# A change to a kernel

A Trainium2 kernel in raw Bass. Each change is traced through the code before it is run; then its result is given, and at the end why.

## The inputs

From the reference program:

~~~python
D_MODEL = 1024
BATCH = 1
SEQ = 128
DEPTH = 2
DEC_BATCH = 1
DEC_SEQ = 128
PAST_LEN = 128
GRID_W = 64
HD = 64
A_HEADS = 8
A_KV_HEADS = 2
A_GROUP = A_HEADS // A_KV_HEADS
WINDOW = 128
BLK = 128
B_HEADS = 4
B_HD = 64
C_HEADS = 8
C_NOPE = 64
C_ROPE = 32
C_V = 64
Q_LORA = 256
KV_LORA = 128
BRANCH_A = A_HEADS * HD
BRANCH_B = B_HEADS * 2 * B_HD
BRANCH_C = C_HEADS * C_V
IN_SPLITS = (A_HEADS * HD, A_KV_HEADS * HD, A_KV_HEADS * HD,
             B_HEADS * 2 * B_HD, B_HEADS * 2 * B_HD, B_HEADS * 2 * B_HD,
             Q_LORA, KV_LORA, C_ROPE, 3 * D_MODEL)
IN_COLS = sum(IN_SPLITS)
N_EXPERTS = 64
TOP_K = 6
N_GROUPS = 8
TOPK_GROUPS = 4
F_EXPERT = 256
F_SHARED = 256
ROUTED_SCALE = 2.5
QBLK = 128
ROPE_BASE = 10000.0
EPS = 1e-6
NEG = -1e30
kernel_name = "hybrid_diffusion_prefix_trunk_step"
~~~

The reference program's inputs, by name, type and shape:

~~~text
x_prompt: float32 [1, 128, 1024]
x_sample: float32 [1, 128, 1024]
cache_swa_k: float32 [1, 2, 128, 2, 64]
cache_swa_v: float32 [1, 2, 128, 2, 64]
cache_dif_k: float32 [1, 2, 128, 4, 2, 64]
cache_dif_v: float32 [1, 2, 128, 4, 128]
cache_mla_ckv: float32 [1, 2, 128, 128]
cache_mla_kpe: float32 [1, 2, 128, 32]
c: float32 [1, 1024]
c_ctx: float32 [1024]
w_mod: float32 [2, 1024, 6144]
b_mod: float32 [2, 6144]
norm_attn_pre: float32 [2, 1024]
norm_attn_post: float32 [2, 1024]
norm_ffn_pre: float32 [2, 1024]
norm_ffn_post: float32 [2, 1024]
w_in: float32 [2, 1024, 5792]
swa_sink: float32 [2, 8]
dif_lq1: float32 [2, 64]
dif_lk1: float32 [2, 64]
dif_lq2: float32 [2, 64]
dif_lk2: float32 [2, 64]
dif_subln: float32 [2, 128]
mla_q_norm: float32 [2, 256]
mla_w_uq: float32 [2, 256, 768]
mla_kv_norm: float32 [2, 128]
mla_w_ukv: float32 [2, 128, 1024]
w_branch_a: float32 [2, 512, 1024]
w_branch_b: float32 [2, 512, 1024]
w_branch_c: float32 [2, 512, 1024]
w_out: float32 [2, 1024, 1024]
router_w: float32 [2, 1024, 64]
router_bias: float32 [2, 64]
moe_w_gate: float32 [2, 64, 1024, 256]
moe_w_up: float32 [2, 64, 1024, 256]
moe_w_down: float32 [2, 64, 256, 1024]
shared_w_gate: float32 [2, 1024, 256]
shared_w_up: float32 [2, 1024, 256]
shared_w_down: float32 [2, 256, 1024]
~~~

## The kernel

This version passes the check below. Parts that the changes do not touch are left out, as marked.

~~~python
import math
from contextlib import ExitStack
import numpy as np
import concourse.bass as bass
from concourse import mybir
from concourse.bass import ds
F32 = mybir.dt.float32
I32 = mybir.dt.int32
U32 = mybir.dt.uint32
ALU = mybir.AluOpType
ACT = mybir.ActivationFunctionType
X = mybir.AxisListType.X
P = 128
D = 1024
KC = D // P
T = 256
DEPTH = 2
# ... lines 18 to 25 left out
N_EXPERTS, N_GROUPS, TOP_K, TOPK_GROUPS, F_EXPERT = 64, 8, 6, 4, 256
ROUTED_SCALE = 2.5
CAP = 64
ROUNDS_OF_8 = CAP // 8
HALF = D // 2
ROW = D + N_EXPERTS
PAIRS = N_EXPERTS // 2
XG = 3
# ... lines 34 to 38 left out
EXPERT_LOADS = 3 * N_EXPERTS
# ... lines 40 to 46 left out
SUMS = 8
ROOT_SCALE = -0.375
Z_JOBS, Z_QC, Z_KVC, Z_VD, Z_GL = 23, 7, 8, 9, 11
# ... lines 50 to 57 stand in the diff
    return job + 1 + (job >= 2) + (job >= Z_KVC)
def rope_tables(dim, rows, first):
    half = dim // 4
    inv = (np.float32(ROPE_BASE) ** (-np.arange(half, dtype=np.float32) / np.float32(half))).astype(np.float32)
    tok = np.arange(P)
    pos = np.stack([tok // GRID_W, tok % GRID_W]).astype(np.float32)
    cos, sin, swap = np.ones((P, P), np.float32), np.zeros((P, P), np.float32), np.zeros((P, P), np.float32)
    for r in range(first, rows):
        j = (r - first) % dim
        axis, i = j // (2 * half), j % (2 * half)
        angle = pos[axis] * inv[i % half]
        cos[r], sin[r] = np.cos(angle), np.sin(angle)
# ... lines 70 to 74 left out
CONSTS = ("ident", "ones", "cos_ab", "sin_ab", "swap_ab", "cos_c", "sin_c", "swap_c")
def constants():
    tables = [np.eye(P, dtype=np.float32), np.ones((P, P), np.float32)]
    tables += rope_tables(HD, P, 0)
# ... lines 79 to 84 stand in the diff
    with ExitStack() as ctx:
        def sb(name, shape, dt=F32):
            return ctx.enter_context(nc.sbuf_tensor(name, shape, dt))
        def sem(name):
            return ctx.enter_context(nc.semaphore(name))
# ... lines 90 to 99 stand in the diff
        parT = sb("parT", [P, PAR_ROWS])
        modT = sb("modT", [P, 48, 2])
        pre1 = sb("pre1", [P, KC, 2])
        pre2 = sb("pre2", [P, KC, 2])
        sums = sb("sums", [P, SUMS])
        roots = sb("roots", [P, SUMS, 3])
        sink = sb("sink", [P, A_HEADS])
        nsink = sb("nsink", [P, A_HEADS])
        rbias = sb("rbias", [P, N_EXPERTS])
        lamc = sb("lamc", [P, 2])
        lame = sb("lame", [P, 4])
        subl = sb("subl", [P, 1])
        condE = sb("condE", [P, KC, 2])
        negm = sb("negm", [P, 2, 4])
        psums = sb("psums", [P, 2, 4])
        sinke = sb("sinke", [P, 2, 4])
# ... lines 116 to 121 stand in the diff
        post_rows = nc.dram_tensor("post_rows", (2, 2, D), F32, kind="Internal").ap()
        table = nc.dram_tensor("h2_table", (T, ROW), F32, kind="Internal").ap()
        region = sb("region", [P, 23936])
        def view(at, *dims):
            n = math.prod(dims)
            v = region[:, at:at + n]
            if len(dims) == 2:
                return v.rearrange("p (a b) -> p a b", a=dims[0])
            if len(dims) == 3:
                return v.rearrange("p (a b c) -> p a b c", a=dims[0], b=dims[1])
            return v
# ... lines 133 to 167 left out
        rw = view(21760, KC, N_EXPERTS)
        postb = view(19456, 2, D)
        xn1 = view(8192, 2, D)
        xn2 = view(6144, 2, D)
        scaled = view(14336, 2, D)
        moe_scaled = view(6144, 2, D)
        h2x = view(3072, 2, ROW)
        xg = view(9216, XG, ROW)
        xe = view(12480, KC, P)
# ... lines 177 to 180 left out
        og = view(14528, D)
        hot = view(15552, T)
        keys = view(15808, T)[0:N_EXPERTS]
        lists = view(16064, CAP)[0:N_EXPERTS]
# ... lines 185 to 190 stand in the diff
        h2T = view(17408, KC, T)
        r_score, r_bias = view(2048, 2, N_EXPERTS), view(2176, 2, N_EXPERTS)
        r_top = view(2304, 2 * N_GROUPS, 8)
        r_gs, r_grep = view(2432, 2, 12), view(2456, 2, 12)
        r_g8, r_gm = view(2480, 2, 8), view(2496, 2, 8)
        r_mask, r_mrep = view(2512, 2, 66), view(2644, 2, 66)
# ... lines 197 to 200 left out
        ring_in = [sem(f"ring_in{i}") for i in range(RING_SLOTS)]
        ring_free = sem("ring_free")
        start_in, consts_in = sem("start_in"), sem("consts_in")
        params_in, weights_in, caches_in, lam_loaded, rw_in = (
            sem("params_in"), sem("weights_in"), sem("caches_in"), sem("lam_loaded"), sem("rw_in"))
        x_ready = sem("x_ready")
        start_tr, cond_exp, cond_ready = sem("start_tr"), sem("cond_exp"), sem("cond_ready")
        params_free, params_tr = sem("params_free"), sem("params_tr")
        mod_done, mod_staged, mod_tr, mod_read, mod_ready = (
            sem("mod_done"), sem("mod_staged"), sem("mod_tr"), sem("mod_read"), sem("mod_ready"))
        sq_ready, ssq_ready, ssq_read, lora_ready = (
            sem("sq_ready"), sem("ssq_ready"), sem("ssq_read"), sem("lora_ready"))
        x_in, post_in, post_sums, rows_out, postb_in = (
            sem("x_in"), sem("post_in"), sem("post_sums"), sem("rows_out"), sem("postb_in"))
        sum_done, xn_ready, xn_tr, h_act, h_dve = (
            sem("sum_done"), sem("xn_ready"), sem("xn_tr"), sem("h_act"), sem("h_dve"))
        z_done, z_ev = sem("z_done"), sem("z_ev")
        prep_done, prep_ev = sem("prep_done"), sem("prep_ev")
        sink_exp = sem("sink_exp")
        lam_dot, lam_exp = sem("lam_dot"), sem("lam_exp")
        scores_done, negm_ready, prob_exp, prob_ready, prob_tr, probT_ready, pv_done, o_ready = (
            sem("scores_done"), sem("negm_ready"), sem("prob_exp"), sem("prob_ready"), sem("prob_tr"),
            sem("probT_ready"), sem("pv_done"), sem("o_ready"))
        od_sum, od_scaled, od_tr, od_ready = sem("od_sum"), sem("od_scaled"), sem("od_tr"), sem("od_ready")
        branch_done, merged_ready = sem("branch_done"), sem("merged_ready")
        wout_done, x1_ready = sem("wout_done"), sem("x1_ready")
        parts_ready, logits_done = sem("parts_ready"), sem("logits_done")
        router_done, route_exp = sem("router_done"), sem("route_exp")
        htok_tr, htok_ready = sem("htok_tr"), sem("htok_ready")
        shid_tr, shid_ready = sem("shid_tr"), sem("shid_ready")
# ... lines 231 to 236 stand in the diff
            sem("xe_tr"), sem("xe_ready"), sem("gu_done"), sem("tanh_ready"), sem("hid_ready"), sem("hid_tr"),
            sem("hidT_ready"), sem("down_done"), sem("og_ready"), sem("hot_ready"))
        comb_done = [sem(f"comb_done{t}") for t in range(2)]
        vector_step = sem("vector_step")
        pass_step, expert_step, tail_step, start_step = (
            sem("pass_step"), sem("expert_step"), sem("tail_step"), sem("start_step"))
        state_out, taken = sem("state_out"), sem("taken")
        y_out = sem("y_out")
# ... lines 245 to 254 left out
        def apart(engine):
            engine.sem_inc(taken, 1)
# ... lines 257 to 288 left out
        def _(pool):
            crow = view(2048, D)
            pool.dma_start(const[:], a["consts"]).then_inc(consts_in, 16)
# ... lines 292 to 301 left out
            for l in range(DEPTH):
# ... lines 303 to 310 left out
                pool.dma_start(rbias[:], at_layer(a["router_bias"], l).broadcast_to([P, N_EXPERTS])).then_inc(params_in, 16)
# ... lines 312 to 337 left out
                apart(pool)
# ... lines 339 to 343 left out
                apart(pool)
                pool.dma_start(rw.rearrange("p k n -> p (k n)"), at_layer(a["w_router"], l).rearrange("o p n -> p (o n)")).then_inc(rw_in, 16)
                def load_post(which):
                    for t in range(2):
                        pool.dma_start(postb[:, t, :], post_rows[which, t:t + 1, :].broadcast_to([P, D])).then_inc(postb_in, 16)
                pool.wait_ge(rows_out, (l + 1) * MOD_BATCH * 16)
                apart(pool)
                load_post(0)
                pool.wait_ge(wout_done, l * 4 + 4)
                apart(pool)
                pool.memset(xg, 0.0).then_inc(xg_set, 1)
# ... lines 355 to 376 stand in the diff
                        pool.indirect_dma_start(xg[:, g % XG, :], None, table, bass.IndirectOffsetOnAxis(ap=row_i[:, g:g + 1], axis=0),
                                                bounds_check=T - 1, oob_is_err=False).then_inc(xg_in[g % XG], 16)
                pool.reg_add(passes, passes, npass)
            pool.wait_ge(state_out, DEPTH * 6 * 16)
            for t, name in enumerate(("y_prompt", "y_sample")):
                pool.wait_ge(x_ready, DEPTH * 2 + t + 1)
                apart(pool)
# ... lines 384 to 386 left out
        def _(pe):
            crow = view(2048, D)
            def transpose(out, in_, n=P):
                return pe.transpose(out, in_, ident[0:n, 0:n])
# ... lines 391 to 397 left out
            for l in range(DEPTH):
# ... lines 399 to 403 left out
                def normalised(call, t, src, bank, frees=0):
                    pe.wait_ge(xn_ready, l * 4 + (2 * call + t + 1))
                    for c in range(KC):
                        last = transpose(PS[:, bank + c // 4, (c % 4) * P:(c % 4 + 1) * P], src[:, t, c * P:(c + 1) * P])
                        if c == 0 and frees:
                            release(last, frees)
                        if c % 4 == 3:
                            last.then_inc(xn_tr, 1)
                def release(first, loads=1):
                    first.then_inc(ring_free, loads)
# ... lines 414 to 561 left out
                pe.matmul(PS[:, 7, 0:T], ones, sq_lora[:, 2, :], start=True, stop=True).then_inc(ssq_ready, 1)
# ... lines 563 to 718 left out
                def router(t):
                    if t:
                        pe.wait_ge(parts_ready, l * 2 + 1)
                    for k in range(KC):
                        tile_ready(t, k)
                        side = (k % 2) * N_EXPERTS
                        last = pe.matmul(PS[side:side + N_EXPERTS, 3, t * P:(t + 1) * P], rw[:, k, :], h2T[:, k, t * P:(t + 1) * P],
                                         start=(k < 2), stop=(k >= KC - 2), skip_group_check=True)
                    last.then_inc(router_done, 1)
                def logits(t):
                    pe.wait_ge(parts_ready, l * 2 + t + 1)
                    pe.matmul(PS[:, 1, t * N_EXPERTS:(t + 1) * N_EXPERTS], partials[:, t, :], stack, start=True, stop=True).then_inc(logits_done, 1)
                def token_rows(t, half):
# ... lines 732 to 746 stand in the diff
                        last = transpose(PS[:, 2 + t, f * P:(f + 1) * P], sh_rows[:, t, f * P:(f + 1) * P])
                    last.then_inc(shid_tr, 1)
                def shared_down(t):
# ... lines 750 to 752 left out
                    pe.wait_ge(htok_ready, l * 4 + 2 * t + 2)
                    for half in range(2):
                        for f in range(2):
                            last = pe.matmul(PS[:, 4 + 2 * t + half, :], shid[:, f, t * P:(t + 1) * P],
                                             down_slot(L_SH + 2)[:, f, half * HALF:(half + 1) * HALF],
                                             start=(f == 0), stop=(f == 1), skip_group_check=True)
                    return last
                normalised(1, 0, xn2, 0, frees=2)
                pe.wait_ge(rw_in, (l + 1) * 16)
# ... lines 762 to 782 stand in the diff
                pe.wait_ge(npass_ready, l + 1)
                apart(pe)
                npass = pe.value_load(npass_i[0:1, 0:1], min_val=1, max_val=4)
                with pe.Fori(0, npass) as p:
                    q = pe.snap(before_l + p)
                    base = pe.snap(rounds + ROUNDS + p * PASS_ROUNDS)
# ... lines 789 to 797 stand in the diff
                                    arrived(n, base)
                                w = ring[:, n % RING_SLOTS, :].rearrange("p (k c) -> p k c", k=4)
                                last = pe.matmul(PS[e * CAP:(e + 1) * CAP, 0, :], xe[:, k, e * CAP:(e + 1) * CAP], w[:, k % 4, :],
                                                 start=(k == 0), stop=(k == KC - 1), skip_group_check=True)
                                if e == 0 and (k == 4 or (k == 0 and g >= 1)):
                                    release(last, 2)
                        last.then_inc(gu_done, 1)
                    def transpose_hidden(g):
# ... lines 806 to 811 stand in the diff
                            arrived(6 * g + 4 + e, base)
                        pe.wait_ge(hidT_ready, pairs + (g + 1))
                        if g >= 1:
                            pe.wait_ge(og_ready, done + 2 * g)
                        for half in range(2):
                            for f in range(2):
                                for e in range(2):
                                    w = down_slot(6 * g + 4 + e)
                                    last = pe.matmul(PS[e * CAP:(e + 1) * CAP, 2 + half, :], hid[:, f, e * CAP:(e + 1) * CAP],
# ... lines 821 to 832 stand in the diff
                    def combine(g, t, frees=0):
                        if t == 0:
                            pe.wait_ge(hot_ready, pairs + (g + 1))
                        for half in range(2):
                            pe.wait_ge(og_ready, done + (2 * g + half + 1))
                            last = pe.matmul(PS[:, 4 + 2 * t + half, :], hot[:, t * P:(t + 1) * P], og[:, half * HALF:(half + 1) * HALF],
                                             start=False, stop=True, skip_group_check=True)
# ... lines 840 to 865 stand in the diff
                pe.reg_add(passes, passes, npass)
        @block.scalar
        def _(act):
            def bank(b):
                return PS[:, b, :]
# ... lines 871 to 876 left out
            for l in range(DEPTH):
# ... lines 878 to 897 left out
                def stage_mod(group):
                    act.wait_ge(mod_done, l * 3 + group + 1)
                    act.activation(mod_rows[:, group, :], bank((1, 5, 6)[group]), ACT.Copy).then_inc(mod_staged, 1)
# ... lines 901 to 903 left out
                for j in range(2):
                    act.activation(qA[:, 2 * j:2 * j + 2, :], halves(projected(j)), ACT.Copy).then_inc(z_ev, 1)
                b = projected(2)
                act.activation(kA[:, 0:T], b[:, 0:T], ACT.Copy).then_inc(z_ev, 1)
                act.activation(vA[:, 0:2, :], halves(b[:, T:2 * T]), ACT.Copy).then_inc(z_ev, 1)
                for j in (3, 4):
                    if j == 4:
                        stage_mod(1)
                    act.activation(qB[:, 2 * j - 6:2 * j - 4, :], halves(projected(j)), ACT.Copy).then_inc(z_ev, 1)
                for j in (5, 6):
                    act.activation(kB[:, 2 * j - 10:2 * j - 8, 0:T], halves(projected(j)), ACT.Copy).then_inc(z_ev, 1)
                act.wait_ge(lam_dot, l + 1)
                act.activation(lame[:, 0:2], lame[:, 2:4], ACT.Exp).then_inc(lam_exp, 1)
                act.activation(qcT, halves(projected(Z_QC)), ACT.Copy).then_inc(z_ev, 1)
                b = projected(Z_KVC)
                act.activation(kvcT, b[:, 0:T], ACT.Copy).then_inc(z_ev, 1)
                act.activation(kC[0:C_QK, 0, 0:T], b[0:C_QK, T:2 * T], ACT.Copy).then_inc(z_ev, 1)
# ... lines 921 to 924 left out
                for j in range(2):
                    act.activation(vB[:, 0:2, j * T:(j + 1) * T], halves(projected(Z_VD + j)), ACT.Copy).then_inc(z_ev, 1)
# ... lines 927 to 948 left out
                def copy_probT(u):
# ... lines 950 to 953 left out
                    act.activation(probT[:, u % 2, 0:n * P], PS[:, 6, 0:n * P], ACT.Copy).then_inc(probT_ready, 1)
# ... lines 955 to 971 left out
                for i in range(2):
                    act.wait_ge(od_tr, l * 2 + i + 1)
                    act.activation(qB[:, 2 * i:2 * i + 2, :], halves(bank(4 + i)), ACT.Copy, scale=subl[:, 0:1]).then_inc(od_ready, 1)
# ... lines 975 to 978 left out
                def residual_sums(t):
                    act.wait_ge(x1_ready, l * 2 + t + 1)
                    sum_of_squares(3 + 2 * t, xr[:, t, :], xn2[:, t, :])
                def take_partials(t):
                    act.wait_ge(router_done, l * 2 + t + 1)
                    act.activation(partials[:, t, :], PS[:, 3, t * P:(t + 1) * P], ACT.Copy).then_inc(parts_ready, 1)
                def take_rows(t, half):
                    act.wait_ge(htok_tr, l * 4 + 2 * t + half + 1)
                    act.activation(h2x[:, t, half * HALF:(half + 1) * HALF], bank(4 + 2 * t + half), ACT.Copy).then_inc(htok_ready, 1)
                def shared_gate(t):
                    act.wait_ge(shared_gu, l * 2 + t + 1)
                    act.activation(sh_th[:, t, :], PS[:, 2 + t, 0:T], ACT.Tanh, scale=0.5).then_inc(shared_tanh, 1)
                def take_shared(t):
                    act.wait_ge(shid_tr, l * 2 + t + 1)
                    act.activation(shid[:, :, t * P:(t + 1) * P], PS[:, 2 + t, 0:2 * P].rearrange("p (f s) -> p f s", f=2), ACT.Copy).then_inc(shid_ready, 1)
                branch_sums(0)
                residual_sums(0)
# ... lines 996 to 1013 stand in the diff
                npass = act.value_load(npass_i[0:1, 0:1], min_val=1, max_val=4)
                with act.Fori(0, npass) as p:
                    q = act.snap(before_l + p)
                    done = act.snap(q * N_EXPERTS)
# ... lines 1018 to 1024 stand in the diff
                            act.wait_ge(hid_ready, done + 2 * g)
                        act.activation(th, PS[:, 0, 0:2 * P], ACT.Tanh, scale=0.5).then_inc(tanh_ready, 1)
                    def take_out(g, half):
                        act.wait_ge(down_done, done + (2 * g + half + 1))
# ... lines 1029 to 1035 stand in the diff
                                take_inputs(g + 1, half)
                        for half in range(2):
                            take_out(g, half)
                for t in range(2):
                    act.wait_ge(comb_done[t], (before_l + npass) * PAIRS)
# ... lines 1041 to 1043 left out
        def _(dve):
            ve = nc.vector
            class Chain:
                def __init__(self, semaphore, base):
                    self.semaphore, self.base, self.n = semaphore, base, 0
                def __call__(self, ins, own=False):
                    self.add(ins)
                    dve.wait_ge(self.semaphore, self.base + self.n)
                    if own:
                        apart(dve)
                def add(self, ins):
# ... lines 1055 to 1066 left out
            for l in range(DEPTH):
                before_l = dve.snap(passes, min_val=0, max_val=8)
                step = Chain(vector_step, l * VECTOR_STEPS)
                def per_column(v, shape, axis):
                    return v.unsqueeze(axis).broadcast_to(shape)
                def rstd(n, src, channels, scratch, eps=EPS):
                    var, y, t = scratch
                    dve.wait_ge(ssq_ready, l * NORMS + n + 1)
                    ve.tensor_scalar(var, src, 1.0 / channels, eps, ALU.mult, ALU.add).then_inc(ssq_read, 1)
# ... lines 1076 to 1099 left out
                def add_normalised(i, t, rows, rows_in, done, eps):
# ... lines 1101 to 1104 left out
                    ve.tensor_tensor(xr[:, t, :], xr[:, t, :], rows[:, t, :], ALU.add).then_inc(done, 1)
                def modulate(call, dst, t, b, scale, shift):
                    dve.wait_ge(xn_tr, l * 8 + (4 * call + 2 * t + 2))
                    for c in range(4, KC):
                        ve.tensor_scalar(dst[:, c, t * P:(t + 1) * P], PS[:, b + 1, (c - 4) * P:(c - 3) * P], scale[:, c, t:t + 1],
                                         shift[:, c, t:t + 1], ALU.mult, ALU.add).then_inc(h_dve, 1)
# ... lines 1111 to 1119 left out
                def mod_add(group, halves):
                    dve.wait_ge(mod_tr, l * 3 + group + 1)
                    src = PS[:, (1, 5, 6)[group], :].rearrange("p (a b g r) -> p a g b r", a=2, b=2, g=4)
                    for a_ in halves:
# ... lines 1124 to 1126 left out
                        ins = ve.tensor_tensor(dst, src[:, a_, :, :, 0:2], bias, ALU.add)
# ... lines 1128 to 1133 left out
                ve.scalar_tensor_tensor(out=pre1[:], in0=modT[:, 8:16, :], scalar=1.0, in1=gain(48), op0=ALU.add, op1=ALU.mult).then_inc(mod_ready, 1)
# ... lines 1135 to 1145 left out
                ve.tensor_copy(kC[C_NOPE:C_QK, :, T:T + P], per_column(b[C_NOPE:C_QK, 2 * P:3 * P], [C_ROPE, C_HEADS, P], 1)).then_inc(prep_ev, 1)
# ... lines 1147 to 1154 left out
                def rotate_heads(i, dst):
                    b = prep(i).rearrange("p (h s) -> p h s", h=4)
                    rotate(dst[:, :, P:T], b, per_column(cst["cos_ab"], [P, 4, P], 1), per_column(cst["sin_ab"], [P, 4, P], 1), rope4).then_inc(prep_ev, 1)
# ... lines 1158 to 1163 left out
                ve.scalar_tensor_tensor(out=pre2[:], in0=modT[:, 32:40, :], scalar=1.0, in1=gain(56), op0=ALU.add, op1=ALU.mult).then_inc(mod_ready, 1)
                dve.wait_ge(post_in, (l + 1) * 16)
                dve.wait_ge(mod_staged, l * 3 + 3)
                for i in range(2):
                    step(ve.tensor_tensor(post_sb[:, i, :], mod_rows[:, 1 + i, i * T:(i + 1) * T], post_pack[:, 2 * i, :], ALU.add))
                    ins = ve.scalar_tensor_tensor(out=post_sb[:, i, :], in0=post_sb[:, i, :], scalar=ROOT_SCALE, in1=post_pack[:, 2 * i + 1, :],
# ... lines 1170 to 1196 left out
                for i in range(2):
                    b = prep(11 + i)[qk].rearrange("p (h s) -> p h s", h=4)
                    rotate(qC[qk, 4 * i:4 * i + 4, P:T], b, per_column(cst["cos_c"][qk, :], [C_QK, 4, P], 1),
                           per_column(cst["sin_c"][qk, :], [C_QK, 4, P], 1), rope4[qk]).then_inc(prep_ev, 1)
# ... lines 1201 to 1228 left out
                def normalise(u):
# ... lines 1230 to 1240 left out
                    ins = ve.tensor_tensor(pr, pr, per_column(r, [P, n, kn], 2), ALU.mult)
                    if br == "B":
                        step(ins)
                        ins = ve.tensor_tensor(prob[:, u % 2, 0:T], prob[:, u % 2, 0:T], prob[:, u % 2, T:2 * T], ALU.add)
# ... lines 1245 to 1259 left out
                for s in range(UNITS + 3):
# ... lines 1261 to 1266 left out
                    if s == UNITS - 1:
# ... lines 1268 to 1270 left out
                        ve.tensor_tensor(od, od, per_column(r, [P, 2 * B_HEADS, P], 2), ALU.mult).then_inc(od_scaled, 1)
# ... lines 1272 to 1274 left out
                for j in range(KC):
# ... lines 1276 to 1281 left out
                    step(ve.tensor_tensor(m, m, merge_t[:, 0, :], ALU.add))
                    ve.tensor_tensor(m, m, merge_t[:, 1, :], ALU.add).then_inc(merged_ready, 1)
                    dve.wait_ge(merged_ready, l * KC + j + 1)
                for t in range(2):
                    add_normalised(2 + 2 * t, t, scaled, 1, x1_ready, 4 * EPS)
                    normalise_x(3 + 2 * t, t, xn2)
                def shared_hidden(t):
                    dve.wait_ge(shared_tanh, l * 2 + t + 1)
                    step(ve.scalar_tensor_tensor(out=sh_th[:, t, :], in0=sh_th[:, t, :], scalar=1.0, in1=PS[:, 2 + t, 0:T], op0=ALU.add, op1=ALU.mult))
                    ve.scalar_tensor_tensor(out=sh_rows[:, t, :], in0=PS[:, 2 + t, T:2 * T], scalar=0.5, in1=sh_th[:, t, :],
# ... lines 1292 to 1298 stand in the diff
                    step(ve.memset(v, -FAR))
                dve.wait_ge(route_exp, l + 1)
                step(ve.tensor_scalar(r_score, r_score, 0.5, 0.5, ALU.mult, ALU.add))
                step(ve.tensor_tensor(r_bias, r_score, per_column(rbias[:], both, 1), ALU.add), own=True)
                for t in range(2):
                    for g in range(N_GROUPS):
                        step.add(ve.max(r_top[:, t * N_GROUPS + g, :], r_bias[:, t, 8 * g:8 * g + 8]))
                dve.wait_ge(vector_step, step.base + step.n)
                tops = r_top.rearrange("p (t g) k -> p t g k", t=2)
                step(ve.tensor_tensor(r_gs[:, :, 0:8], tops[:, :, :, 0], tops[:, :, :, 1], ALU.add), own=True)
                for t in range(2):
                    step.add(ve.max(r_g8[:, t, :], r_gs[:, t, 0:8]))
                dve.wait_ge(vector_step, step.base + step.n)
                step(ve.memset(r_g8[:, :, TOPK_GROUPS:8], -FAR), own=True)
# ... lines 1313 to 1327 stand in the diff
                step(ve.memset(r_m8[:, :, TOP_K:8], -FAR), own=True)
                for t in range(2):
                    step.add(ve.match_replace(out=r_mrep[:, t, :], in_to_replace=r_m8[:, t, :], in_values=r_mask[:, t, :], imm_value=FAR))
                dve.wait_ge(vector_step, step.base + step.n)
                ve.tensor_scalar(sel[:], r_mrep[:, :, 0:N_EXPERTS], FAR / 2, None, ALU.is_ge).then_inc(sel_ready, 1)
                dve.wait_ge(sel_ready, l + 1)
                step(ve.tensor_tensor(gatew[:], r_score, sel[:], ALU.mult))
                step(ve.reduce_sum(r_sum, gatew[:], X))
# ... lines 1336 to 1343 stand in the diff
                    step(ve.scalar_tensor_tensor(out=r_np, in0=r_most, scalar=k * CAP + 0.5, in1=r_np, op0=ALU.is_gt, op1=ALU.add))
                ve.tensor_copy(npass_i[:], r_np).then_inc(npass_ready, 1)
                shared_hidden(1)
                dve.wait_ge(npass_ready, l + 1)
                apart(dve)
                npass = dve.value_load(npass_i[0:1, 0:1], min_val=1, max_val=4)
                dve.sem_inc(params_free, 1)
                assert step.n == VECTOR_STEPS, step.n
                with dve.Fori(0, npass) as p:
                    q = dve.snap(before_l + p)
# ... lines 1354 to 1359 stand in the diff
                            pstep(ve.max(eight, keys), own=True)
                        else:
# ... lines 1362 to 1371 stand in the diff
                        ve.scalar_tensor_tensor(out=act_g, in0=th, scalar=1.0, in1=PS[:, 0, 0:2 * P],
                                                op0=ALU.add, op1=ALU.mult).then_inc(expert_step, 1)
                        dve.wait_ge(expert_step, pairs + (g + 1))
                        for e in range(2):
                            rows = slice(e * CAP, (e + 1) * CAP)
                            ve.scalar_tensor_tensor(out=hid_rows[rows], in0=PS[rows, 0, 2 * P:4 * P],
                                                    scalar=xg[rows, g % XG, D + 2 * g + e:D + 2 * g + e + 1], in1=act_g[rows],
                                                    op0=ALU.mult, op1=ALU.mult).then_inc(hid_ready, 1)
                    def spread(g):
                        if g >= 1:
                            dve.wait_ge(comb_done[1], pairs + g)
                        ve.tensor_scalar(hot, tokkey, keyT[:, g:g + 1], None, ALU.is_equal).then_inc(hot_ready, 1)
# ... lines 1384 to 1386 left out
                    for g in range(PAIRS):
# ... lines 1388 to 1400 left out
def pack_blocks(w):
    out = np.zeros((DEPTH, LOADS, P, 2048), np.float32)
    for l in range(DEPTH):
# ... lines 1404 to 1421 left out
        for half in range(2):
            for b, name in enumerate(("w_branch_a", "w_branch_b", "w_branch_c")):
                put(L_BR + 3 * half + b, w[name][l][:, 512 * half:512 * half + 512])
        gate_up = np.concatenate([w["shared_w_gate"][l], w["shared_w_up"][l]], axis=1)
# ... lines 1426 to 1437 left out
def pack_experts(w):
    gate_up = np.concatenate([w["moe_w_gate"], w["moe_w_up"]], axis=3)
    gate_up = gate_up.reshape(DEPTH, N_EXPERTS, 2, 4, P, 2 * F_EXPERT).transpose(0, 1, 2, 4, 3, 5).reshape(DEPTH, N_EXPERTS, 2, P, 2048)
    down = rows_by_partition(w["moe_w_down"]).reshape(DEPTH, N_EXPERTS, 1, P, 2048)
    return np.ascontiguousarray(np.concatenate([gate_up, down], axis=2))
# ... lines 1443 to 1449 left out
def kernel(**inputs):
# ... lines 1451 to 1453 left out
    tables, lams = constants()
# ... lines 1455 to 1461 left out
    ins = {name: nc.dram_tensor(f"in_{name}", v.shape, mybir.dt.from_np(v.dtype), kind="ExternalInput").ap()
# ... lines 1463 to 1467 left out
~~~

## The check

Each version is built for the chip and then run in the instruction-level simulator with its race detector on. The run must end, and the outputs must be finite and agree with the reference within bounds. A version can fail by a data race, a semaphore race, a deadlock, NaN or inf, wrong values, a read of memory that it has not written, or a refusal by the build. The simulator fills memory that was never written with NaN and refuses most reads of bytes that still belong to an earlier tile.

## Change 1, to the kernel above

~~~diff
--- before.py
+++ after.py
@@ -50,8 +50,8 @@
 PREP_JOBS = 25
 NORMS = 2
 UNITS = 18
-VECTOR_STEPS = 248
-PASS_STEPS = 16
+VECTOR_STEPS = 246
+PASS_STEPS = 18
 TAIL_STEPS = 16
 ATT = [(br, t, g) for br in "ABC" for t, n in ((0, 2), (1, 4)) for g in range(n)]
 def projections_out(job):
@@ -79,6 +79,8 @@
     tables += rope_tables(C_ROPE, C_QK, C_NOPE)
     tables.append(np.tile(T - np.arange(T, dtype=np.float32), (P, 1)))
     tables.append(np.tile(np.eye(N_EXPERTS, dtype=np.float32), (2, 1)))
+    tables.append(np.triu(np.ones((P, P), np.float32), 1))
+    tables.append(np.repeat(T - np.arange(T, dtype=np.float32).reshape(2, P).T, 2, axis=1))
     lam = [[0.8 - 0.6 * math.exp(-0.3 * l), 1.0 - (0.8 - 0.6 * math.exp(-0.3 * l))] for l in range(DEPTH)]
     return np.concatenate(tables, axis=1), np.array(lam, np.float32)
 def hybrid_layers(nc, a, o):
@@ -90,10 +92,10 @@
         PS = ctx.enter_context(nc.psum_tensor("PS", [P, 8, 512], F32))
         ring = sb("ring", [P, RING_SLOTS, 2048])
         xr = sb("xr", [P, 2, D])
-        const = sb("const", [P, len(CONSTS) * P + T + N_EXPERTS])
+        const = sb("const", [P, len(CONSTS) * P + T + N_EXPERTS + P + 4])
         cst = {n: const[:, i * P:(i + 1) * P] for i, n in enumerate(CONSTS)}
         tokkey = const[:, len(CONSTS) * P:len(CONSTS) * P + T]
-        stack = const[:, len(CONSTS) * P + T:]
+        stack, ahead, tok_column = (const[:, len(CONSTS) * P + T:][:, i:i + n] for i, n in ((0, N_EXPERTS), (N_EXPERTS, P), (N_EXPERTS + P, 4)))
         ident, ones = cst["ident"], cst["ones"]
         condT = sb("condT", [P, KC, 32])
         prow = sb("prow", [PAR_ROWS, P])
@@ -116,6 +118,7 @@
         prec = sb("prec", [P, 2, 4])
         sel = sb("sel", [P, 2, N_EXPERTS])
         gatew = sb("gatew", [P, 2, N_EXPERTS])
+        ranks = sb("ranks", [P, 4])
         npass_i = sb("npass_i", [P, 1], I32)
         od_ssq = sb("od_ssq", [P, 2 * B_HEADS])
         od_norm = sb("od_norm", [P, 3, 2 * B_HEADS])
@@ -185,6 +188,7 @@
         keyT = view(16128, PAIRS)
         row_i = view(16160, PAIRS).bitcast(U32)
         shid = view(0, 2, T)
+        first_hot = view(1024, 2, P)
         sh_th = view(5248, 2, T)
         sh_rows = view(16384, 2, T)
         partials = view(16896, 2, P)
@@ -231,6 +235,8 @@
         shared_gu, shared_tanh, shared_hid = sem("shared_gu"), sem("shared_tanh"), sem("shared_hid")
         sel_ready, keys_tr, npass_ready = sem("sel_ready"), sem("keys_tr"), sem("npass_ready")
         xg_set, gw_ready, table_in = sem("xg_set"), sem("gw_ready"), sem("table_in")
+        ranks_done, first_hot_ready, first_done, first_rows = (
+            sem("ranks_done"), sem("first_hot_ready"), sem("first_done"), sem("first_rows"))
         list_ready, list_tr, rows_ready = sem("list_ready"), sem("list_tr"), sem("rows_ready")
         xg_in = [sem(f"xg_in{i}") for i in range(XG)]
         xe_tr, xe_ready, gu_done, tanh_ready, hid_ready, hid_tr, hidT_ready, down_done, og_ready, hot_ready = (
@@ -355,22 +361,28 @@
                 pool.wait_ge(x1_ready, (l + 1) * 2)
                 apart(pool)
                 load_post(1)
-                pool.wait_ge(htok_ready, l * 4 + 4)
+                for t in range(2):
+                    pool.wait_ge(htok_ready, l * 4 + 2 * t + 2)
+                    apart(pool)
+                    pool.dma_start(table[P * t:P * (t + 1), 0:D], h2x[:, t, 0:D]).then_inc(table_in, 16)
                 pool.wait_ge(gw_ready, l + 1)
                 apart(pool)
                 for t in range(2):
-                    pool.dma_start(table[P * t:P * (t + 1), :], h2x[:, t, :]).then_inc(table_in, 16)
+                    pool.dma_start(table[P * t:P * (t + 1), D:ROW], h2x[:, t, D:ROW]).then_inc(table_in, 16)
                 pool.wait_ge(npass_ready, l + 1)
                 apart(pool)
                 npass = pool.value_load(npass_i[0:1, 0:1], min_val=1, max_val=4)
-                pool.wait_ge(table_in, (l + 1) * 32)
+                pool.wait_ge(table_in, (l + 1) * 64)
                 pool.wait_ge(xg_set, l + 1)
                 apart(pool)
                 with pool.Fori(0, npass) as p:
                     q = pool.snap(pool.snap(passes, min_val=0, max_val=8) + p)
-                    pool.wait_ge(rows_ready, q + 1)
+                    pool.wait_ge(first_rows, q + 1)
                     apart(pool)
                     for g in range(PAIRS):
+                        if g == 1:
+                            pool.wait_ge(rows_ready, q + 1)
+                            apart(pool)
                         if g >= XG:
                             pool.wait_ge(hid_ready, q * N_EXPERTS + 2 * (g - XG + 1))
                             apart(pool)
@@ -732,15 +744,16 @@
                     for c in range(4):
                         last = transpose(PS[:, 4 + 2 * t + half, c * P:(c + 1) * P], h2T[:, 4 * half + c, t * P:(t + 1) * P])
                     last.then_inc(htok_tr, 1)
-                def shared_gate_up(t):
-                    for k in range(KC):
+                def shared_gate_up(t, steps=range(KC)):
+                    for k in steps:
                         if t == 0 and k % 4 == 0:
                             arrived(L_SH + k // 4)
                         last = pe.matmul(PS[:, 2 + t, :], h2T[:, k, t * P:(t + 1) * P], wide(L_SH + k // 4)[:, k % 4, :],
                                          start=(k == 0), stop=(k == KC - 1))
                         if t == 1 and k == 4:
                             release(last)
-                    last.then_inc(shared_gu, 1)
+                    if k == KC - 1:
+                        last.then_inc(shared_gu, 1)
                 def shared_transposes(t):
                     pe.wait_ge(shared_hid, l * 2 + t + 1)
                     for f in range(2):
@@ -762,21 +775,28 @@
                 router(0)
                 for half in range(2):
                     token_rows(0, half)
-                shared_gate_up(0)
+                shared_gate_up(0, range(3))
+                normalised(1, 1, xn2, 6)
+                shared_gate_up(0, range(3, 5))
                 logits(0)
-                normalised(1, 1, xn2, 6)
                 router(1)
-                token_rows(1, 0)
+                shared_gate_up(0, range(5, 6))
                 logits(1)
-                token_rows(1, 1)
-                shared_transposes(0)
+                shared_gate_up(0, range(6, KC))
+                for half in range(2):
+                    token_rows(1, half)
                 shared_gate_up(1)
                 pe.wait_ge(sel_ready, l + 1)
                 release(pe.matmul(PS[:, 0, 0:N_EXPERTS], ones, sel[:, 0, :], start=True, stop=False))
                 pe.matmul(PS[:, 0, 0:N_EXPERTS], ones, sel[:, 1, :], start=False, stop=True)
-                for t in range(2):
-                    last = transpose(PS[0:N_EXPERTS, 0, P + t * P:P + (t + 1) * P], sel[:, t, :])
+                r0 = N_EXPERTS
+                pe.matmul(PS[:, 0, r0:r0 + 2], ahead, sel[:, 0, 0:2], start=True, stop=True, skip_group_check=True)
+                pe.matmul(PS[:, 0, r0 + 2:r0 + 4], ahead, sel[:, 1, 0:2], start=True, stop=False, skip_group_check=True)
+                pe.matmul(PS[:, 0, r0 + 2:r0 + 4], ones, sel[:, 0, 0:2], start=False, stop=True, skip_group_check=True).then_inc(ranks_done, 1)
+                for t in range(2):
+                    last = transpose(PS[0:N_EXPERTS, 1, P + t * P:P + (t + 1) * P], sel[:, t, :])
                 last.then_inc(keys_tr, 1)
+                shared_transposes(0)
                 shared_down(0)
                 shared_transposes(1)
                 release(shared_down(1))
@@ -789,9 +809,18 @@
                     done = pe.snap(q * N_EXPERTS)
                     pairs = pe.snap(q * PAIRS)
                     pe_gathers = [pe.snap(q * (16 * len(range(i, PAIRS, XG)))) for i in range(XG)]
+                    def transpose_lists():
+                        pe.wait_ge(list_ready, q + 1)
+                        apart(pe)
+                        for e in range(2):
+                            last = pe.matmul(PS[e * CAP:(e + 1) * CAP, 2, 0:PAIRS], lists, ident[0:N_EXPERTS, e:N_EXPERTS:2],
+                                             start=True, stop=True)
+                        last.then_inc(list_tr, 1)
                     def gate_up(g):
                         pe.wait_ge(xe_ready, done + (2 * g + 2))
                         for k in range(KC):
+                            if g == 0 and k == 3:
+                                transpose_lists()
                             for e in range(2):
                                 n = 6 * g + 2 * (k // 4) + e
                                 if k % 4 == 0:
@@ -806,6 +835,8 @@
                         pe.wait_ge(hid_ready, done + (2 * g + 2))
                         for f in range(2):
                             last = transpose(PS[:, 0, f * P:(f + 1) * P], hid_rows[:, f * P:(f + 1) * P])
+                            if f == 0 and g == 0:
+                                release(last, 2)
                         last.then_inc(hid_tr, 1)
                     def down(g):
                         for e in range(2):
@@ -821,12 +852,13 @@
                                                      w[:, f, half * HALF:(half + 1) * HALF], start=(f == 0), stop=(f == 1), skip_group_check=True)
                             last.then_inc(down_done, 1)
                     def transpose_inputs(g, half, frees=0):
+                        bank = 3 if g == 0 and half else 1
                         if half == 0:
                             pe.wait_ge(xg_in[g % XG], pe_gathers[g % XG] + 16 * (g // XG + 1))
-                        if g >= 1 or half:
+                        if g >= 1:
                             pe.wait_ge(xe_ready, done + (2 * g + half))
                         for c in range(4):
-                            last = transpose(PS[:, 1, c * P:(c + 1) * P], xg[:, g % XG, (4 * half + c) * P:(4 * half + c + 1) * P])
+                            last = transpose(PS[:, bank, c * P:(c + 1) * P], xg[:, g % XG, (4 * half + c) * P:(4 * half + c + 1) * P])
                             if c == 0 and frees:
                                 release(last, frees)
                         last.then_inc(xe_tr, 1)
@@ -840,26 +872,27 @@
                             if half == 0 and frees:
                                 release(last, frees)
                         last.then_inc(comb_done[t], 1)
-                    pe.wait_ge(list_ready, q + 1)
-                    apart(pe)
-                    for e in range(2):
-                        last = pe.matmul(PS[e * CAP:(e + 1) * CAP, 0, 0:PAIRS], lists, ident[0:N_EXPERTS, e:N_EXPERTS:2],
-                                         start=True, stop=True)
-                    last.then_inc(list_tr, 1)
+                    pe.wait_ge(first_hot_ready, (q + 1) * 4)
+                    for t in range(2):
+                        last = pe.matmul(PS[:, 1, 0:2], first_hot[:, t, :], tok_column[:, 2 * t:2 * t + 2], start=(t == 0), stop=(t == 1))
+                    last.then_inc(first_done, 1)
                     for half in range(2):
                         transpose_inputs(0, half)
-                    for g in range(PAIRS):
+                    gate_up(0)
+                    transpose_hidden(0)
+                    down(0)
+                    for half in range(2):
+                        transpose_inputs(1, half)
+                    for g in range(1, PAIRS):
                         more = g + 1 < PAIRS
                         gate_up(g)
                         if more:
                             transpose_inputs(g + 1, 0, frees=2)
-                        if g >= 1:
-                            combine(g - 1, 0, frees=0 if more else 2)
+                        combine(g - 1, 0, frees=0 if more else 2)
                         transpose_hidden(g)
                         if more:
                             transpose_inputs(g + 1, 1)
-                        if g >= 1:
-                            combine(g - 1, 1)
+                        combine(g - 1, 1)
                         down(g)
                     for t in range(2):
                         combine(PAIRS - 1, t, frees=0 if t else 2)
@@ -996,18 +1029,18 @@
                 branch_sums(1)
                 modulate(1, h2T, 0, 0, pre2, modT[:, 24:32, :], KC)
                 take_partials(0)
+                residual_sums(1)
                 for half in range(2):
                     take_rows(0, half)
-                residual_sums(1)
-                shared_gate(0)
                 modulate(1, h2T, 1, 6, pre2, modT[:, 24:32, :], 4)
                 take_partials(1)
                 act.wait_ge(logits_done, l * 2 + 2)
                 act.activation(r_score, bank(1)[:, 0:2 * N_EXPERTS].rearrange("p (t e) -> p t e", t=2), ACT.Tanh, scale=0.5).then_inc(route_exp, 1)
+                shared_gate(0)
                 for half in range(2):
                     take_rows(1, half)
+                shared_gate(1)
                 take_shared(0)
-                shared_gate(1)
                 take_shared(1)
                 act.wait_ge(npass_ready, l + 1)
                 apart(act)
@@ -1018,7 +1051,7 @@
                     pairs = act.snap(q * PAIRS)
                     def take_inputs(g, half):
                         act.wait_ge(xe_tr, done + (2 * g + half + 1))
-                        act.activation(xe[:, 4 * half:4 * half + 4, :].rearrange("p k s -> p (k s)"), bank(1), ACT.Copy).then_inc(xe_ready, 1)
+                        act.activation(xe[:, 4 * half:4 * half + 4, :].rearrange("p k s -> p (k s)"), bank(3 if g == 0 and half else 1), ACT.Copy).then_inc(xe_ready, 1)
                     def half_tanh(g):
                         act.wait_ge(gu_done, pairs + (g + 1))
                         if g >= 1:
@@ -1029,7 +1062,12 @@
                         act.activation(og[:, half * HALF:(half + 1) * HALF], bank(2 + half), ACT.Copy).then_inc(og_ready, 1)
                     for half in range(2):
                         take_inputs(0, half)
-                    for g in range(PAIRS):
+                    half_tanh(0)
+                    for half in range(2):
+                        take_out(0, half)
+                    for half in range(2):
+                        take_inputs(1, half)
+                    for g in range(1, PAIRS):
                         half_tanh(g)
                         if g + 1 < PAIRS:
                             for half in range(2):
@@ -1292,7 +1330,6 @@
                                             op0=ALU.mult, op1=ALU.mult).then_inc(shared_hid, 1)
                 dve.wait_ge(mod_ready, (l + 1) * 2)
                 modulate(1, h2T, 1, 6, pre2, modT[:, 24:32, :])
-                shared_hidden(0)
                 both = [P, 2, N_EXPERTS]
                 FAR = 3.0e38
                 for v in (r_gs[:, :, 8:12], r_mask[:, :, N_EXPERTS:N_EXPERTS + 2]):
@@ -1313,15 +1350,11 @@
                 for t in range(2):
                     step.add(ve.match_replace(out=r_grep[:, t, :], in_to_replace=r_g8[:, t, :], in_values=r_gs[:, t, :], imm_value=FAR))
                 dve.wait_ge(vector_step, step.base + step.n)
-                step(ve.tensor_scalar(r_gm, r_grep[:, :, 0:8], FAR / 2, None, ALU.is_ge))
-                grouped = [P, 2, N_GROUPS, 8]
-                for t in range(2):
-                    step(ve.tensor_tensor(r_mask[:, t, 0:N_EXPERTS].rearrange("p (g k) -> p g k", g=8), r_bias[:, t, :].rearrange("p (g k) -> p g k", g=8),
-                                          per_column(r_gm[:, t, :], grouped[0:1] + grouped[2:], 2), ALU.mult))
-                step(ve.tensor_scalar(r_gm, r_gm, 1e30, -1e30, ALU.mult, ALU.add))
-                for t in range(2):
-                    v = r_mask[:, t, 0:N_EXPERTS].rearrange("p (g k) -> p g k", g=8)
-                    step(ve.tensor_tensor(v, v, per_column(r_gm[:, t, :], grouped[0:1] + grouped[2:], 2), ALU.add), own=True)
+                step(ve.tensor_scalar(r_gm, r_grep[:, :, 0:8], FAR / 2, 2e30, ALU.is_ge, ALU.mult))
+                for t in range(2):
+                    grouped = [P, N_GROUPS, 8]
+                    step(ve.scalar_tensor_tensor(out=r_mask[:, t, 0:N_EXPERTS].rearrange("p (g k) -> p g k", g=8), in0=per_column(r_gm[:, t, :], grouped, 2),
+                                                 scalar=-1e30, in1=r_bias[:, t, :].rearrange("p (g k) -> p g k", g=8), op0=ALU.add, op1=ALU.min), own=True)
                 for t in range(2):
                     step.add(ve.max(r_m8[:, t, :], r_mask[:, t, 0:N_EXPERTS]))
                 dve.wait_ge(vector_step, step.base + step.n)
@@ -1336,8 +1369,11 @@
                 step(ve.reciprocal(r_sum, r_sum))
                 step(ve.tensor_scalar(r_sum, r_sum, 0.5 * ROUTED_SCALE, None, ALU.mult))
                 ve.tensor_tensor(h2x[:, :, D:ROW], gatew[:], per_column(r_sum, both, 2), ALU.mult).then_inc(gw_ready, 1)
+                shared_hidden(0)
+                dve.wait_ge(ranks_done, l + 1)
+                step(ve.tensor_scalar(ranks[:], PS[:, 0, N_EXPERTS:N_EXPERTS + 4], -1.0, float(T), ALU.mult, ALU.add))
                 dve.wait_ge(keys_tr, l + 1)
-                step(ve.tensor_tensor(keys, PS[0:N_EXPERTS, 0, P:P + T], tokkey[0:N_EXPERTS], ALU.mult))
+                step(ve.tensor_tensor(keys, PS[0:N_EXPERTS, 1, P:P + T], tokkey[0:N_EXPERTS], ALU.mult))
                 step(ve.reduce_max(r_most, PS[:, 0, 0:N_EXPERTS], X))
                 step(ve.tensor_scalar(r_np, r_most, CAP + 0.5, 1.0, ALU.is_gt, ALU.add))
                 for k in (2, 3):
@@ -1354,6 +1390,12 @@
                     done = dve.snap(q * N_EXPERTS)
                     pairs = dve.snap(q * PAIRS)
                     pstep = Chain(pass_step, q * PASS_STEPS)
+                    for j in range(4):
+                        t, e = divmod(j, 2)
+                        ve.tensor_scalar(first_hot[:, t, e * CAP:(e + 1) * CAP], tokkey[:, 0:CAP], ranks[:, j:j + 1], sel[:, t, e:e + 1],
+                                         ALU.is_equal, ALU.mult).then_inc(first_hot_ready, 1)
+                    dve.wait_ge(first_hot_ready, (q + 1) * 4)
+                    apart(dve)
                     for r in range(ROUNDS_OF_8):
                         eight = lists[:, 8 * r:8 * r + 8]
                         if r < ROUNDS_OF_8 - 1:
@@ -1362,10 +1404,14 @@
                             ve.max(eight, keys).then_inc(list_ready, 1)
                             dve.wait_ge(list_ready, q + 1)
                             apart(dve)
+                        if r == 0:
+                            dve.wait_ge(first_done, q + 1)
+                            pstep(ve.tensor_scalar(row_i[:, 0:1], PS[:, 1, 0:1], -1.0, float(T), ALU.mult, ALU.add), own=True)
                         pstep(ve.match_replace(out=keys, in_to_replace=eight, in_values=keys, imm_value=0.0), own=True)
                     dve.wait_ge(list_tr, q + 1)
-                    pstep(ve.tensor_copy(keyT, PS[:, 0, 0:PAIRS]))
-                    ve.tensor_scalar(row_i, keyT, -1.0, float(T), ALU.mult, ALU.add).then_inc(rows_ready, 1)
+                    pstep(ve.tensor_copy(keyT, PS[:, 2, 0:PAIRS]))
+                    ve.tensor_scalar(row_i[:, 1:PAIRS], keyT[:, 1:PAIRS], -1.0, float(T), ALU.mult, ALU.add).then_inc(rows_ready, 1)
+                    pstep(ve.tensor_scalar(ranks[:], ranks[:], float(CAP), None, ALU.add))
                     assert pstep.n == PASS_STEPS, pstep.n
                     def hidden(g):
                         dve.wait_ge(tanh_ready, pairs + (g + 1))
~~~

### Trace

**Step 1. The hunks in order.**
- Constants: `VECTOR_STEPS` 248→246, `PASS_STEPS` 16→18.
- `constants()` gains a strict upper-triangular 128x128 table and a [128,4] token-key table. `const` widens by `P + 4` and is split into `stack`, `ahead`, `tok_column`.
- New SBUF: `ranks` [P,4], and `first_hot` = region words 1024..1279.
- New semaphores: `ranks_done`, `first_hot_ready`, `first_done`, `first_rows`.
- Pool: table stores are split into columns 0:D and D:ROW, and the `table_in` target is 64 per layer. Gather 0 waits for `first_rows`; gathers from 1 on wait for `rows_ready`.
- PE, shared part: `shared_gate_up(0)` is sliced, `normalised(1, 1, ...)` moves earlier, ranks go to bank 0 columns 64:68, sel transposes go to bank 1, and `shared_transposes(0)` moves later.
- PE, expert part: `transpose_lists` into bank 2 inside `gate_up(0)`, the first-list matmul into bank 1, bank 3 for input half 1 of g=0, g=0 peeled from the loop, a release in `transpose_hidden(0)`.
- Scalar: reordered to match, with the same peeling.
- - Vector: shorter mask chain, `shared_hidden(0)` later, `ranks`, `first_hot`, an early `row_i[:, 0:1]`, keys from bank 1, keyT from bank 2, and `ranks` plus CAP once the lists of a pass are done.

**Step 2. Constants.** `np.repeat(..., 2, axis=1)` of a [128,2] array gives 4 columns, with t=0 in 0:2 and t=1 in 2:4. Widths are 64+128+4 after `tokkey`, equal to the declared `T + N_EXPERTS + P + 4`. The slices line up.

**Step 3. Step counts.** The mask chain had 1+2+1+2 = 6 steps and now has 1+2 = 3. `ranks` adds 1, so 248−3+1 = 246. A pass had 7 `max` steps, 8 `match_replace` steps and 1 keyT copy, 16 in all. It gains the `row_i[:, 0:1]` step and the last `ranks` step, giving 18. Both asserts hold. Note that the early `row_i` write is counted as a `pstep`, so it is handed to the `Chain` on `pass_step`.

**Step 4. Table stores.** Columns 0:D of half t go after `htok_ready` reaches l*4+2t+2 (2, then 4). `take_rows` gives those increments half by half. The D:ROW part goes after `gw_ready`. Four stores of 16 make 64 per layer, matching `pool.wait_ge(table_in, (l + 1) * 64)`, a full count. The Vector write of `h2x[:, :, D:ROW]` shares no columns with the earlier stores. No race here.

**Step 5. Shared part on PE and Scalar.** Can the reorder cross-wait? PE issues `router(0)`, rows 0, gate-up k 0..2, then `normalised(1, 1)`, which needs `residual_sums(1)`. Scalar reaches that after `take_partials(0)`, which needs `router_done` 1, already issued by PE. Next `logits(0)` needs `parts_ready` 1, also before. `router(1)` in bank 3 waits for the same. `shared_gate_up(1)` starts in bank 3 after `logits(1)`, which waited for `parts_ready` l*2+2, so Scalar is done with bank 3. Bank 2's group sets start only at k=0, and the interleaved work lands in banks 1, 3, 4 to 7, so its partial sum survives. `shared_gu` is issued once per t because of `if k == KC - 1`.

**Step 6. Ranks and keys.** Bank 0 holds counts in 0:64, then start flags at columns 64:66 and 66:68. The Trainium skill's PSUM page says a starting matmul clears the written-bits of the whole bank on the 32-partition quadrants it writes, and leaves the data. The count group is closed by then, and the `ones` matmul at 66:68 accumulates right after its own starter set the bits there. The sums are right. Bank 1 receives the transposes after `sel_ready`, which follows `route_exp`, the Scalar read of bank 1. Vector reads bank 0 after `ranks_done`, and PE next writes bank 0 in `gate_up`, far behind `npass_ready`. The intervening PE writes are to bank 1, then banks 2 and up.

**Step 7. First-list values.** `ranks` = 256 − rank. `tokkey[:, 0:CAP]` is 256 − i, so `is_equal` selects slot i = rank, masked by `sel[:, t, e]`. Both pointer scalars are fp32. `first_hot` times `tok_column` yields 256 − token for a filled slot and 0 for an empty one; `row_i` becomes the token or 256, which the bounds check skips. Once the lists of a pass are done, adding 64 moves to ranks 64..127. Values are sound.

**Step 8. Who releases gather 0?** Pool, for each pass:
`pool.wait_ge(first_rows, q + 1)`, with q = 0 first, so the value needed is 1.
A name's increments must be looked up. `first_rows` is created in this diff, so no unchanged line, printed or left out, can name it. Among the added lines it occurs twice: in the `sem("first_rows")` definition and in this wait. The Vector line that should announce the row is
`pstep(ve.tensor_scalar(row_i[:, 0:1], PS[:, 1, 0:1], -1.0, float(T), ALU.mult, ALU.add), own=True)`.
It carries no `.then_inc(first_rows, 1)`. `pstep` is `Chain(pass_step, q * PASS_STEPS)`, whose wait is on `self.semaphore`, that is `pass_step`. The body of `Chain.add` is partly left out, but it is unchanged and cannot name the new semaphore. By contrast `rows_ready`, `first_done`, `first_hot_ready` and `ranks_done` each have their `then_inc`.

So `first_rows` stays 0.

**Step 9. Following the stop.** Layer 0, pass 0: PE issues the first-list matmul and increments `first_done`, Vector writes `row_i[:, 0:1]` and goes on through its rounds to `list_ready` 1. Pool sits at `first_rows >= 1`, before the g loop, so not even gather 0 is issued. PE then waits in `transpose_inputs(0, 0)` for `xg_in[0]` >= 16, which only gather 0 raises. `transpose_lists` sits later in PE order, inside `gate_up(0)`, so `list_tr` stays 0 and Vector stops at `dve.wait_ge(list_tr, q + 1)`. Scalar waits for `xe_tr` 1. All four are stopped, on every schedule.

**Step 10. Remaining places.** The bank 3 use for g=0 half 1 is read by Scalar before `xe_ready` 2, which `gate_up(0)` awaits, ahead of `down(0)`. Bank 2's lists are read before `hidden(0)`, so before `down(0)`. The moved release in `transpose_hidden(0)` replaces the `frees=2` of the old g=0 trip. No earlier failure appears. Other users of region words 1024..1279 stand partly in left-out lines.

**Step 11. Weighing.** The certain fault is the wait on `first_rows` with no increment anywhere. It is met in the first pass of layer 0, before any gathered row is used. The forecast is a hang, found when the simulator stops.

Verdict before the run: it deadlocks (chance of passing: 3 in 100).

### Result

The version deadlocked.

~~~text
DeadlockException: Deadlock detected!
simulate(): machine quiescent with 23 timeline(s) still parked — deadlock:
  core 0 I-11312: parked on SemWait { wait: SyncWait { sync_type: semaphore, id: 190, ant_name: Some("list_tr"), wait_mode: sem_ge_reg, wait_value: None, wait_reg: Some("DVE_tmp_11219") }, receive_overhead_ns: 7 }
  core 0 I-1228: parked on SemWait { wait: SyncWait { sync_type: semaphore, id: 188, ant_name: Some("first_rows"), wait_mode: sem_ge_reg, wait_value: None, wait_reg: Some("Pool_tmp_1225") }, receive_overhead_ns: 8 }
  core 0 I-13006: parked on SemWait { wait: SyncWait { sync_type: semaphore, id: 112, ant_name: Some("ring_free"), wait_mode: sem_ge_reg, wait_value: None, wait_reg: Some("SP_tmp_326") }, receive_overhead_ns: 0 }
  core 0 I-3134: parked on SemWait { wait: SyncWait { sync_type: semaphore, id: 192, ant_name: Some("xg_in0"), wait_mode: sem_ge_reg, wait_value: None, wait_reg: Some("PE_tmp_3131") }, receive_overhead_ns: 29 }
[cut]
~~~

## Trying a fix

Step 8 already found this fault, and step 9 its spread. The message parks I-1228 on `first_rows`, a wait through `Pool_tmp_1225`; `list_tr` and `xg_in0` are the Vector and PE stops behind it. The `row_i[:, 0:1]` write must itself signal `first_rows`.

~~~diff
--- before.py
+++ after.py
@@ -52,5 +52,5 @@
 UNITS = 18
 VECTOR_STEPS = 246
-PASS_STEPS = 18
+PASS_STEPS = 17
 TAIL_STEPS = 16
 ATT = [(br, t, g) for br in "ABC" for t, n in ((0, 2), (1, 4)) for g in range(n)]
@@ -1407,5 +1407,7 @@
                         if r == 0:
                             dve.wait_ge(first_done, q + 1)
-                            pstep(ve.tensor_scalar(row_i[:, 0:1], PS[:, 1, 0:1], -1.0, float(T), ALU.mult, ALU.add), own=True)
+                            ve.tensor_scalar(row_i[:, 0:1], PS[:, 1, 0:1], -1.0, float(T), ALU.mult, ALU.add).then_inc(first_rows, 1)
+                            dve.wait_ge(first_rows, q + 1)
+                            apart(dve)
                         pstep(ve.match_replace(out=keys, in_to_replace=eight, in_values=keys, imm_value=0.0), own=True)
                     dve.wait_ge(list_tr, q + 1)
~~~

The row write now raises `first_rows` once per pass on its completion, so Pool issues gather 0 with the row in place, and PE overwrites bank 1 only after that gather. The write no longer counts on `pass_step`, so 17 steps remain for the assert. The Vector wait keeps the old separation. The remaining risk is a fault hidden so far, most likely in the peeled first trip or in left-out users of region words 1024 to 1279. Chance of passing: 86 in 100.

The patched version passed the check.

The run confirms that gather 0 needed an increment of `first_rows`, and that 17 steps meet the assert; it was not run on a chip. The patch cures the fault. Its `dve.wait_ge(first_rows, q + 1)` and `apart(dve)` are not part of the cure: they hold back a `match_replace` that touches only `keys` and `eight`, as the replaced `pstep(..., own=True)` already did. The reordered hunks were not tested alone.

## Why change 1 failed

The deciding rule comes from the code: a wait for a count needs an increment that names the same semaphore, on a path that does not itself depend on the wait. Before the change Pool waited for `rows_ready`, which the one write of all of `row_i` raised, so gather 0 had a producer.

A chip would hang as well; the Trainium skill's page on debugging hangs names unsatisfiable semaphore waits as a cause. Chip behaviour is not run.

The trace in hindsight. Step 8 decided it, by searching the increments of the new name and finding only its definition and the wait; step 9 then gave the chain of stops.

Two clauses are false. Step 5 says "the interleaved work lands in banks 1, 3, 4 to 7". Between the slices of `shared_gate_up(0)` come `normalised(1, 1, xn2, 6)` (banks 6 and 7), both `logits` (bank 1) and `router(1)` (bank 3); the rows in banks 4 and 5 are transposed before the first slice. Its conclusion about bank 2 stands. Step 8 calls the body of `Chain.add` partly left out, but none of it is printed; that the body is unchanged, and so cannot name the new semaphore, still holds. Step 9's "which only gather 0 raises" is loose: with `xg_in[g % XG]` and `XG = 3`, gathers 3, 6 and so on raise `xg_in[0]` too, but Pool issues gather 0 first and here issues none.

Scalar waiting for `xe_tr` is read from the code; the cut message does not show it. The message also shows a wait on `ring_free` through `SP_tmp_326`, which step 9 does not name. Step 10's users of words 1024..1279 rested on left-out lines; the patched version met no fault there.

To carry over. When a change adds a semaphore and a wait on it, find what raises that semaphore, be it a `then_inc`, a `sem_inc` or a helper that is given it, and see that this is reached without passing the wait. A producer wrapped in a step counter such as `pstep` counts on the counter's semaphore, so it does not raise the new one by itself.
